# A change to a kernel

A Trainium2 kernel in Tile. Each change is traced through the code before it is run; then its result is given, and at the end why.

## The inputs

From the reference program:

~~~python
D_MODEL = 1024
BATCH = 1
SEQ = 512
DEPTH = 2
N_HEADS = 8
N_KV_HEADS = 2
HEAD_DIM = 64
GQA_GROUP = N_HEADS // N_KV_HEADS
ATTN_WIDTH = N_HEADS * HEAD_DIM
KV_WIDTH = N_KV_HEADS * HEAD_DIM
WINDOW = 128
BLOCK = 128
ROPE_THETA = 500000.0
ROT_DIM = HEAD_DIM // 4
POOL_SIZES = (2, 4, 8, 16)
POOL_WIDTH = D_MODEL // 2
POOL_GROUP = POOL_WIDTH // len(POOL_SIZES)
N_BRANCHES = 2
IN_WIDTH = ATTN_WIDTH + 2 * KV_WIDTH + POOL_WIDTH + N_BRANCHES * D_MODEL
D_FF = 2816
EPS = 1e-6
kernel_name = "hybrid_swa_pool_macaron_encoder"
_drawn_inputs = setup_inputs
def setup_inputs(seed: int = 0) -> dict:
    key = jax.random.key(seed)
    ks = jax.random.split(key, 22)
    L = DEPTH
    return {
        "x": jax.random.normal(ks[0], (BATCH, SEQ, D_MODEL), jnp.float32),
        "ffn1_norm": _gain(ks[1], (L, D_MODEL)),
        "ffn1_w1": _w(ks[2], (L, D_MODEL, D_FF), D_MODEL),
        "ffn1_w3": _w(ks[3], (L, D_MODEL, D_FF), D_MODEL),
        "ffn1_w2": _w(ks[4], (L, D_FF, D_MODEL), D_FF),
        "mix_norm": _gain(ks[5], (L, D_MODEL)),
        "w_in": _w(ks[6], (L, D_MODEL, IN_WIDTH), D_MODEL),
        "b_gate": 0.02 * jax.random.normal(ks[7], (L, N_BRANCHES * D_MODEL), jnp.float32),
        "attn_sink": 0.5 * jax.random.normal(ks[8], (L, N_HEADS), jnp.float32),
        "pool_w": _w(ks[9], (L, len(POOL_SIZES), POOL_GROUP, POOL_GROUP), POOL_GROUP),
        "pool_scale": _gain(ks[10], (L, POOL_WIDTH)),
        "w_branch_attn": _w(ks[11], (L, ATTN_WIDTH, D_MODEL), ATTN_WIDTH),
        "w_branch_pool": _w(ks[12], (L, POOL_WIDTH, D_MODEL), POOL_WIDTH),
        "w_out": _w(ks[13], (L, D_MODEL, D_MODEL), D_MODEL),
        "ffn2_norm": _gain(ks[14], (L, D_MODEL)),
        "ffn2_w1": _w(ks[15], (L, D_MODEL, D_FF), D_MODEL),
        "ffn2_w3": _w(ks[16], (L, D_MODEL, D_FF), D_MODEL),
        "ffn2_w2": _w(ks[17], (L, D_FF, D_MODEL), D_FF),
        "final_norm": _gain(ks[18], (D_MODEL,)),
    }
def setup_inputs(seed=0):
    import zlib
    import numpy as np
    out = dict(_drawn_inputs(seed))
    spreads = {}
    factors = {'b_gate': 8.0, 'attn_sink': 25.66}
    for name, (base, spread) in spreads.items():
        noise = np.random.default_rng([zlib.crc32(name.encode()), seed]).standard_normal(out[name].shape)
        drawn = base * np.exp(spread * noise) if base else spread * noise
        out[name] = __import__('jax').numpy.asarray(drawn.astype(out[name].dtype))
    for name, factor in factors.items():
        out[name] = (out[name] * factor).astype(out[name].dtype)
    return out
~~~

## The kernel

This version passes the check below. Parts that the changes do not touch are left out, as marked.

~~~python
from contextlib import ExitStack
import numpy as np
import concourse.bass as bass
import concourse.tile as tile
from concourse import mybir
from concourse._compat import with_exitstack
F32 = mybir.dt.float32
F32R = mybir.dt.float32r
AF = mybir.ActivationFunctionType
ALU = mybir.AluOpType
AX = mybir.AxisListType
PSUM = bass.MemoryType.PSUM
P = 128
D = 1024
S = 512
DEPTH = 2
KD = D // P
NT = S // P
H = 8
HD = 64
KVH = 2
GRP = H // KVH
AW = H * HD
KVW = KVH * HD
PW = D // 2
PG = 4
POOLS = (2, 4, 8, 16)
DFF = 2816
KF = DFF // P
ROT = HD // 4
HALF = ROT // 2
WINDOW = 128
# ... lines 33 to 42 stand in the diff
_COLS = {}
def _layout():
    _COLS["g1", 0] = (0, KD)
    _COLS["ident"] = (KD, P)
    at = KD + P
    for l in range(DEPTH):
        for name, n in (("g1", KD), ("gm", KD), ("g2", KD), ("bg", 2 * KD), ("ps", PG), ("sk", H)):
            if (name, l) not in _COLS:
                _COLS[name, l] = (at, n)
                at += n
    for name, n in (("cos", NT * HALF), ("sin", NT * HALF), ("ic", PG * 2 * HALF), ("mask", 3 * P)):
        _COLS[name] = (at, n)
        at += n
    return at
NCOLS = _layout()
@with_exitstack
def encoder_kernel(ctx, tc, x, vec, gfin, w1a, w3a, w2a, w_in, pool_w, w_ba, w_bp, w_out, w1b, w3b, w2b, out):
# ... lines 60 to 66 stand in the diff
    pp = ctx.enter_context(tc.tile_pool(name="pp", bufs=8, space=PSUM))
    counter = [0]
    def uniq(s):
        counter[0] += 1
# ... lines 71 to 80 stand in the diff
    first = KD + P
    nc.scalar.dma_start(out=vt[:, :first], in_=vec[:, :first])
    ones = cst.tile([P, P], F32R, name="ones")
    nc.vector.memset(f(ones), 1.0)
    warm = sm.tile([P, 1], F32, tag="warm", name="warm", bufs=1)
    nc.scalar.activation(warm, f(ones)[:, :1], AF.Sigmoid)
    identr = cst.tile([P, P], F32R, name="identr")
    def col(key, i=0, n=1):
        at = _COLS[key][0] + i
        return vt[:, at : at + n]
    ident = col("ident", 0, P)
    blank = tmp(F32R)
    nc.gpsimd.memset(f(blank), 0.0)
    idle = bank()
    for _ in range(WARM):
        nc.tensor.matmul(idle, lhsT=ones, rhs=blank, start=True, stop=True)
    nsk = cst.tile([P, DEPTH * H], F32, name="nsk")
    def tables():
        nc.scalar.dma_start(out=vt[:, first:], in_=vec[:, first:])
# ... lines 100 to 145 stand in the diff
    def ksteps(k0, k1, step=KC):
        return [(k, min(step, k1 - k)) for k in range(k0, k1, step)]
# ... lines 148 to 156 stand in the diff
                        piece(wsrc(w3, k, n, 0, 256))
# ... lines 158 to 170 stand in the diff
    C_KV, C_P, C_GA, C_GB = AW, AW + 2 * KVW, AW + 2 * KVW + PW, AW + 2 * KVW + PW + D
    for l in range(DEPTH):
        plan_ffn(w1a[l], w3a[l], w2a[l], l == 0, False)
        wi = w_in[l]
        for k, n in ksteps(0, KD, 2):
            piece(wsrc(wi, k, n, 0, 512))
        plan_pair(wi, C_KV)
        for c in range(2):
            plan_pair(wi, C_P + 256 * c)
        for c in range(4):
            plan_pair(wi, C_GA + 256 * c)
            if c == 3:
                piece([(0, P, (PG, P), pool_w[l].rearrange("g c d -> c g d"))])
        for c in range(4):
            if c == 0:
                for e in range(ATT_GB):
                    plan_pair(wi, C_GB + 256 * e)
            if c >= ATT_GB:
                plan_pair(wi, C_GB + 256 * c)
            piece(wsrc(w_bp[l], 0, 4, 256 * c, 256))
            rows = w_ba[l].rearrange("(g r d) c -> g d r c", g=KVH, r=GRP)
            piece([(g * HD, (g + 1) * HD, (GRP, 256), rows[g][:, :, 256 * c : 256 * (c + 1)]) for g in range(KVH)])
        for c in range(4):
            plan_pair(w_out[l], 256 * c)
        plan_ffn(w1b[l], w3b[l], w2b[l], False, l == DEPTH - 1)
    def mm3(ps, lh, ll, rh, rl, start, stop):
        nc.tensor.matmul(ps, lhsT=lh, rhs=rh, start=start, stop=False)
        nc.tensor.matmul(ps, lhsT=lh, rhs=rl, start=False, stop=False)
        nc.tensor.matmul(ps, lhsT=ll, rhs=rh, start=False, stop=stop)
    def pair(us, k0=0, k1=KD, between=None):
        ps = [bank(), bank()]
        for k, n in ksteps(k0, k1):
            wh, wl = weights()
            for j in range(n):
                if between is not None:
                    between()
                uh, ul = us[k + j - k0]
                for t in range(2):
                    c = slice(t * P, (t + 1) * P)
                    first, last = k + j == k0, k + j == k1 - 1
                    mm3(ps[t], wh[:, j, c], wl[:, j, c], uh, ul, first, last)
        return ps
# ... lines 213 to 225 stand in the diff
    class Norm:
        def __init__(self):
            self.acc = None
        def add(self, src, eng=None):
            if self.acc is None:
                self.acc = sm.tile([P, 512], F32, tag="acc", name=uniq("acc"), bufs=1)
                nc.scalar.activation(self.acc, src, AF.Square)
            else:
                sq = tmp()
                nc.scalar.activation(sq, src, AF.Square)
                (eng or nc.vector).tensor_tensor(out=self.acc, in0=self.acc, in1=sq, op=ALU.add)
        def split(self):
            self.h, self.l = tmp(F32R), tmp(F32R)
            split_sb(self.acc, self.h, self.l)
        def root(self, r, total, n):
            v, s, t = tmp()[:, :n], tmp()[:, :n], tmp()[:, :n]
            nc.vector.tensor_scalar(v, total, 1.0 / D, EPS, ALU.mult, ALU.add)
            nc.scalar.activation(s, v, AF.Sqrt)
            nc.vector.reciprocal(out=r, in_=s)
            nc.vector.tensor_tensor(out=t, in0=r, in1=r, op=ALU.mult)
            nc.vector.tensor_tensor(out=t, in0=t, in1=v, op=ALU.mult)
            nc.vector.tensor_scalar(t, t, -0.5, 1.5, ALU.mult, ALU.add)
            nc.vector.tensor_tensor(out=r, in0=r, in1=t, op=ALU.mult)
        def rows(self):
            ps = bank()
            nc.tensor.matmul(ps, lhsT=ones, rhs=self.h, start=True, stop=False)
            nc.tensor.matmul(ps, lhsT=ones, rhs=self.l, start=False, stop=True)
            r = sm.tile([P, 512], F32, tag="rrow", name=uniq("rrow"), bufs=1)
            self.root(r, ps, 512)
            return r
        def cols(self):
            ps = bank()
            for t in range(NT):
                c = slice(t * P, (t + 1) * P)
                nc.tensor.matmul(ps[:, 2 * t : 2 * t + 2], lhsT=self.h[:, c], rhs=ones[:, :2], start=True, stop=False)
                nc.tensor.matmul(ps[:, 2 * t : 2 * t + 2], lhsT=self.l[:, c], rhs=ones[:, :2], start=False, stop=True)
            r = sm.tile([P, NT], F32, tag="rcol", name=uniq("rcol"), bufs=2)
            self.root(r, ps[:, : 2 * NT].rearrange("p (t e) -> p t e", e=2)[:, :, 0], NT)
            return r
    xs = []
    for k in range(KD):
# ... lines 267 to 275 stand in the diff
        for k, n in ksteps(0, KD, 2):
# ... lines 277 to 283 stand in the diff
                uh, ul = us[k + j]
                for b in range(2):
                    for t in range(2):
                        c = slice(t * P, (t + 1) * P)
                        mm3(ps[b][t], w[b][0][:, j, c], w[b][1][:, j, c], uh, ul, k + j == 0, k + j == KD - 1)
        return us, norm, ps
    def residual(k, ps, scale, gain):
        if scale == 1.0:
            nc.vector.tensor_tensor(out=xs[k], in0=ps, in1=xs[k], op=ALU.add)
        else:
            nc.vector.scalar_tensor_tensor(out=xs[k], in0=ps, scalar=scale, in1=xs[k], op0=ALU.mult, op1=ALU.add)
        if gain is not None:
            u = gained(xs[k], col(gain, k))
# ... lines 297 to 303 stand in the diff
            ta = []
            for t in range(2):
                a = tmp()
                nc.vector.tensor_tensor(out=a, in0=p[t], in1=r, op=ALU.mult)
                s = tmp()
                nc.scalar.activation(s, a, AF.Sigmoid)
                nc.vector.tensor_tensor(out=a, in0=a, in1=s, op=ALU.mult)
                nc.vector.tensor_tensor(out=a, in0=a, in1=r, op=ALU.mult)
                ta.append(a)
            return ta
        def gated(p, ta, gs):
# ... lines 315 to 347 stand in the diff
        for e in range(2):
# ... lines 349 to 361 stand in the diff
        ps = [[bank() for _ in range(NT)] for _ in range(2)]
        for e in range(2):
            for k, n in ksteps(f0, f1 - KC, 2):
                wh, wl = weights()
                for j in range(n):
                    gh, gl = gs[k + j - f0]
                    for t in range(NT):
                        c = slice(t * P, (t + 1) * P)
                        mm3(ps[e][t], gh[:, c], gl[:, c], wh[:, j, :], wl[:, j, :], k + j == f0, False)
        tail = []
        for e in range(2):
            tail.append([w for _ in ksteps(f1 - KC, f1, 2) for w in weights()])
        for t in range(NT):
            c = slice(t * P, (t + 1) * P)
            ss = sm.tile([P, 2], F32, tag="ss", name=uniq("ss"))
            for e in range(2):
                for k in range(KC):
                    gh, gl = gs[f1 - KC + k - f0]
                    mm3(ps[e][t], gh[:, c], gl[:, c], *tail[e][k], False, k == KC - 1)
                v = xn[t][e]
                nc.vector.scalar_tensor_tensor(out=v, in0=ps[e][t], scalar=0.5, in1=v, op0=ALU.mult, op1=ALU.add)
                sq = tmp()
                nc.scalar.activation(sq, v, AF.Square, accum_out=ss[:, e : e + 1])
                nc.vector.tensor_tensor(out=v, in0=v, in1=gf[e], op=ALU.mult)
            tot, r = (sm.tile([P, 1], F32, tag=n, name=uniq(n)) for n in ("tot", "rf"))
            nc.vector.tensor_tensor(out=tot, in0=ss[:, 0:1], in1=ss[:, 1:2], op=ALU.add)
            Norm().root(r, tot, 1)
            nc.vector.tensor_scalar(xn[t][0], xn[t][0], r, None, ALU.mult)
            nc.sync.dma_start(out=out[c, :512], in_=xn[t][0])
            nc.scalar.activation(xn[t][1], xn[t][1], AF.Copy, scale=r)
            nc.scalar.dma_start(out=out[c, 512:], in_=xn[t][1])
    def mixer(l, us, norm, gain):
        norm.split()
        pq = [bank() for _ in range(NT)]
        for k, n in ksteps(0, KD, 2):
            wh, wl = weights()
            for j in range(n):
                uh, ul = us[k + j]
                for t in range(NT):
                    c = slice(t * P, (t + 1) * P)
                    first, last = k + j == 0, k + j == KD - 1
                    mm3(pq[t], uh[:, c], ul[:, c], wh[:, j, :], wl[:, j, :], first, last)
# ... lines 404 to 415 stand in the diff
            nc.vector.tensor_tensor(out=t2, in0=m[2], in1=m[3], op=ALU.add)
        qs = [[], []]
        for t in range(NT):
# ... lines 419 to 425 stand in the diff
                nc.vector.tensor_tensor(out=v[:, :, 1, :], in0=src, in1=f(v[:, :, 0, :]), op=ALU.subtract)
                qs[g].append(q)
        pk = [bank() for _ in range(NT)]
        for k, n in ksteps(0, KD):
            wh, wl = weights()
            for j in range(n):
                uh, ul = us[k + j]
                for t in range(NT):
# ... lines 434 to 441 stand in the diff
            for g in range(KVH):
                src = pk[t][:, P + g * HD : P + (g + 1) * HD]
                hi, lo = (vs[g][:, t * P + e * HD : t * P + (e + 1) * HD] for e in (g, 1 - g))
                nc.scalar.activation(hi, src, AF.Copy, scale=rc[:, t : t + 1])
                nc.vector.scalar_tensor_tensor(
                    out=lo, in0=src, scalar=rc[:, t : t + 1], in1=f(hi), op0=ALU.mult, op1=ALU.subtract
                )
        ks = []
        for t in range(NT):
# ... lines 451 to 457 stand in the diff
            for u in range(2):
                nc.vector.tensor_tensor(out=v[:, :, 1, u, :], in0=kv, in1=f(v[:, :, 0, u, :]), op=ALU.subtract)
            ks.append(q)
        pls, wins = [], []
        def finish(n):
            for _ in range(n):
                g = len(pls)
                w = POOLS[g]
                s, a = wins.pop(0)
                o = tmp()
                nc.vector.scalar_tensor_tensor(
                    out=o, in0=s[:, PAD : PAD + S], scalar=1.0 / w, in1=a[:, PAD : PAD + S], op0=ALU.mult, op1=ALU.subtract
                )
                e = w // 2
                for side, at in ((0, 0), (1, S - e)):
                    ic = col("ic", (g * 2 + side) * HALF, e)
                    z = sm.tile([P, HALF], F32, tag="edge", name=uniq("edge"), bufs=4)[:, :e]
                    nc.vector.tensor_tensor(out=z, in0=s[:, PAD + at : PAD + at + e], in1=ic, op=ALU.mult)
                    nc.vector.tensor_tensor(out=o[:, at : at + e], in0=z, in1=a[:, PAD + at : PAD + at + e], op=ALU.subtract)
                pls.append(split_sb(o))
        for c in range(2):
            ps = pair(us)
            if c == 0:
                r = norm.rows()
            for t in range(2):
                g = 2 * c + t
                w = POOLS[g]
                n = S + 2 * PAD
                a = tmp(n=n)
                nc.gpsimd.memset(a[:, :PAD], 0.0)
                nc.gpsimd.memset(a[:, PAD + S :], 0.0)
                nc.vector.tensor_tensor(out=a[:, PAD : PAD + S], in0=ps[t], in1=r, op=ALU.mult)
                s = a
                lo, hi = 1, n
                b = tmp(n=n)
                nc.gpsimd.tensor_tensor(out=b[:, lo:hi], in0=a[:, lo - 1 : hi - 1], in1=a[:, lo:hi], op=ALU.add)
                s = b
                m = 1
                while 2 * m < w:
                    lo, hi = lo + m, hi - m
                    b = tmp(n=n)
                    nc.gpsimd.tensor_tensor(out=b[:, lo:hi], in0=s[:, lo - m : hi - m], in1=s[:, lo + m : hi + m], op=ALU.add)
                    s, m = b, 2 * m
                wins.append((s, a))
            if c == 0:
                finish(2)
        kt = [[None, None], [None, None]]
        qt = [None] * H
        def turn_k(g, e):
            ps = bank()
# ... lines 508 to 532 stand in the diff
            q = qt[h][:, i * P : (i + 1) * P]
            keys = slice(j0 * P, j1 * P)
            nc.tensor.matmul(ps[:, :n], lhsT=q, rhs=kt[g][0][:, keys], start=True, stop=False)
# ... lines 536 to 542 stand in the diff
                scalar=LEAST,
                op0=ALU.add,
                op1=ALU.max,
                accum_out=live[h]["m"][:, i : i + 1],
            )
            if i == NT - 1:
                softmax(h)
        def softmax(h):
            m, nm, den, es, s = (live[h][n] for n in ("m", "nm", "den", "es", "s"))
            k = l * H + h
            nc.vector.tensor_scalar(nm, m, -(HD**-0.5), nsk[:, k : k + 1], ALU.mult, ALU.min)
# ... lines 554 to 560 stand in the diff
            nc.scalar.activation(es, nm, AF.Exp, bias=col(("sk", l), h))
            nc.vector.tensor_tensor(out=den, in0=den, in1=es, op=ALU.add)
# ... lines 563 to 569 stand in the diff
        def turn(h, z):
            j = order[z]
            s = live[h]["s"]
            i0, i1 = span(j)
# ... lines 574 to 582 stand in the diff
        def values(h):
            g, i4 = divmod(h, GRP)
            pts = live.pop(h)["pts"]
            po = bank()
            for z, j in enumerate(order):
                i0, i1 = span(j)
                n = (i1 - i0) * P
                q = slice(i0 * P, i1 * P)
                c = slice(j * P, (j + 1) * P)
                ph, pl = pts[z]
# ... lines 593 to 599 stand in the diff
            nc.vector.tensor_tensor(out=o, in0=po[rows, :], in1=o, op=ALU.add)
            live["out"] = nc.scalar.activation(at_h[i4][rows, :], o, AF.Copy)
            nc.vector.tensor_tensor(out=at_l[i4][rows, :], in0=o, in1=f(at_h[i4][rows, :]), op=ALU.subtract)
        heads = [g * GRP + i for i in range(GRP) for g in range(KVH)]
        steps = []
        for n in range(H + 2):
            if n == 0:
                steps += [(turn_k, 0, 0), (turn_k, 0, 1), (turn_q, heads[0]), (turn_k, 1, 0), (turn_k, 1, 1)]
            if n < H - 1:
                steps.append((turn_q, heads[n + 1]))
            if n < H:
                steps += [(scores, heads[n], i) for i in range(NT)]
            if 0 <= n - 2 < H:
                steps.append((values, heads[n - 2]))
            if 0 <= n - 1 < H:
                steps += [(turn, heads[n - 1], z) for z in range(NT)]
        total, slots, done = len(steps), (4 + ATT_GB) * KD - ATT_WAIT, [-ATT_WAIT, 0]
        def attend():
            done[0] += 1
            while done[1] * slots < done[0] * total and done[1] < total:
                fn, *a = steps[done[1]]
                fn(*a)
                done[1] += 1
        mix = []
        gates = []
# ... lines 625 to 631 stand in the diff
                with tc.issue_after(live["max"].ins):
                    finish(1)
            if c == 3:
                wh, wl = weights()
                for g in range(PG):
                    ps = bank()
                    mm3(ps, wh[:, g, :], wl[:, g, :], pls[g][0], pls[g][1], True, True)
# ... lines 639 to 645 stand in the diff
        for _ in range(ATT_GB):
            gate_b(attend)
        zs = []
        for c in range(4):
            if c >= ATT_GB:
                gate_b()
            with tc.issue_after(live["out"].ins):
                for t in range(2):
                    k = 2 * c + t
                    nc.scalar.activation(gbs[k], gbs[k], AF.Sigmoid, bias=col(("bg", l), KD + k))
                    nc.scalar.activation(gates[k], gates[k], AF.Sigmoid, bias=col(("bg", l), k))
            yp = pair(mix, 0, 4)
            for t in range(2):
                nc.vector.tensor_tensor(out=gbs[2 * c + t], in0=yp[t], in1=gbs[2 * c + t], op=ALU.mult)
            ya = pair(list(zip(at_h, at_l)), 0, 4)
            for t in range(2):
                a = gates[2 * c + t]
                nc.vector.tensor_tensor(out=a, in0=ya[t], in1=a, op=ALU.mult)
                nc.vector.tensor_tensor(out=a, in0=a, in1=gbs[2 * c + t], op=ALU.add)
                zs.append(split_sb(a))
        nx["us"], nx["norm"] = [], Norm()
        for c in range(4):
            ps = pair(zs)
            for t in range(2):
                residual(2 * c + t, ps[t], 1.0, gain)
        return nx["us"], nx["norm"]
# ... lines 672 to 681 stand in the diff
def _tables():
    freq = np.float32(1.0) / (np.float32(THETA) ** (np.arange(0, ROT, 2, dtype=np.float32) / np.float32(ROT)))
    ang = np.arange(S, dtype=np.float32)[:, None] * freq[None, :]
    fold = lambda a: a.reshape(NT, P, HALF).transpose(1, 0, 2).reshape(P, NT * HALF)
    ic = np.ones((PG, 2, HALF), np.float32)
    t = np.arange(S)
    for g, w in enumerate(POOLS):
        cnt = np.clip(t + w // 2, 0, S) - np.clip(t - w // 2, 0, S)
        ic[g, 0, : w // 2] = 1.0 / cnt[: w // 2]
        ic[g, 1, : w // 2] = 1.0 / cnt[S - w // 2 :]
    q = np.arange(P)[:, None]
    k = np.arange(3 * P)[None, :] - P
    mask = np.where(np.abs(q - k) <= WINDOW, 0.0, NEG)
    rows = np.broadcast_to(ic.reshape(1, -1), (P, PG * 2 * HALF))
    return [a.astype(np.float32) for a in (fold(np.cos(ang)), fold(np.sin(ang)), rows, mask)]
def kernel(**inputs):
    import concourse.bacc as _bacc
    import concourse.tile as _tile
    from concourse.bass_utils import run_bass_kernel_spmd as _run
# ... lines 701 to 703 left out
    for l in range(DEPTH):
        cols += [fold(a["ffn1_norm"][l])] if l else []
        cols += [fold(a[n][l]) for n in ("mix_norm", "ffn2_norm", "b_gate", "pool_scale")]
        cols.append(np.broadcast_to(a["attn_sink"][l][None, :], (P, H)))
    vec = np.ascontiguousarray(np.concatenate(cols + _tables(), axis=1))
    send = {"x": np.ascontiguousarray(a["x"].reshape(S, D).T), "vec": vec, "gfin": a["final_norm"]}
    send.update({n: a[n] for n in _WEIGHTS})
    nc = _bacc.Bacc("TRN2", target_bir_lowering=False, num_devices=1)
    arrays, args = {}, []
    for name, v in send.items():
        arrays[f"in_{name}_dram"] = v
        args.append(nc.dram_tensor(f"in_{name}_dram", v.shape, mybir.dt.from_np(v.dtype), kind="ExternalInput").ap())
    args.append(nc.dram_tensor("out_0_dram", (S, D), F32, kind="ExternalOutput").ap())
    with _tile.TileContext(nc) as tc:
        encoder_kernel(tc, *args)
    r = _run(nc, [arrays], core_ids=[0])
    return r.results[0]["out_0_dram"].reshape(1, S, D)
~~~

## The check

Each version is built for the chip and then run in the instruction-level simulator with its race detector on. The run must end, and the outputs must be finite and agree with the reference within bounds. A version can fail by a data race, a semaphore race, a deadlock, NaN or inf, wrong values, a read of memory that it has not written, or a refusal by the build. The simulator fills memory that was never written with NaN and refuses most reads of bytes that still belong to an earlier tile. Tile gives a tile its slot at its first write; tiles of one tag take their slots in the order in which the code first writes them, while other ready work may be reordered; a deadlock over slots is found when the kernel is built.

## Change 1, to the kernel above

~~~diff
--- before.py
+++ after.py
@@ -33,10 +33,15 @@
 THETA = 500000.0
 EPS = 1e-6
 PAD = 16
+HT = S // 2
+ACTS = 21
+RAWS = 9
+SPLITS = 4
 NEG = -1e30
 LEAST = -3e38
 KC = 4
-HALVES = ((0, 12), (12, 22))
+LEAD = 9
+PORTIONS = ((0, 6), (6, 14), (14, 22))
 ATT_WAIT = 4
 ATT_GB = 4
 WARM = 9
@@ -60,7 +65,7 @@
     nc = tc.nc
     cst = ctx.enter_context(tc.tile_pool(name="cst", bufs=1))
     xp = ctx.enter_context(tc.tile_pool(name="xp", bufs=1))
-    act = ctx.enter_context(tc.tile_pool(name="act", bufs=56))
+    act = ctx.enter_context(tc.tile_pool(name="act", bufs=ACTS))
     wp = ctx.enter_context(tc.tile_pool(name="wp", bufs=4))
     tp = ctx.enter_context(tc.tile_pool(name="tp", bufs=2))
     sm = ctx.enter_context(tc.tile_pool(name="sm", bufs=4))
@@ -71,10 +76,21 @@
         return f"{s}_{counter[0]}"
     def bank(shape=(P, 512)):
         return pp.tile(list(shape), F32, tag="bank", name=uniq("bank"))
-    def slot(dt=F32, n=512):
-        return act.tile([P, n], dt, tag="slot", name=uniq("slot"))
+    def big(dt=F32R):
+        return act.tile([P, 1024], dt, tag="big", name=uniq("big"))
+    def two(dt=F32R, pool=None):
+        t = (pool or big)(dt)
+        return t[:, :512], t[:, 512:]
+    pending = {}
+    def slot(dt=F32, key="any"):
+        if key in pending:
+            return pending.pop(key)
+        a, pending[key] = two(dt)
+        return a
+    def raw_tile(dt=F32):
+        return wp.tile([P, 1024], dt, tag="raw", name=uniq("raw"), bufs=RAWS)
     def tmp(dt=F32, n=512):
-        return tp.tile([P, n], dt, tag="tmp", name=uniq("tmp"), bufs=8)
+        return tp.tile([P, n], dt, tag="tmp", name=uniq("tmp"), bufs=10)
     def f(ap):
         return ap.bitcast(F32)
     vt = cst.tile([P, NCOLS], F32, name="vt")
@@ -100,46 +116,55 @@
         nc.vector.tensor_copy(out=identr, in_=ident)
         for l in range(DEPTH):
             nc.vector.tensor_scalar(nsk[:, l * H : (l + 1) * H], col(("sk", l), 0, H), -1.0, None, ALU.mult)
-    specs = []
+    uses = []
+    events = {}
     held = set()
-    state = {"load": 0, "split": 0, "use": 0}
-    raws, parts = {}, {}
-    LOAD_AHEAD, SPLIT_AHEAD = 4, 2
+    state = {"use": 0, "event": -LEAD}
+    raws, parts, loaded = {}, {}, set()
+    def event(at, fn, *args):
+        events.setdefault(max(at, -LEAD), []).append((fn, args))
     def piece(parts_of):
-        specs.append(parts_of)
-    def do_load(i):
-        raw = wp.tile([P, 1024], F32, tag="raw", name=uniq("raw"), bufs=3)
-        for lo, hi, shape, src in specs[i]:
+        i = len(uses)
+        uses.append(parts_of)
+        event(i - 4, do_load, i, parts_of)
+        event(i - 2, do_split, i)
+    def load(raw, parts_of):
+        for lo, hi, shape, src in parts_of:
             k, c = shape
             nc.sync.dma_start(out=raw[lo:hi, : k * c].rearrange("p (k c) -> p k c", k=k), in_=src)
-        raws[i] = raw
+    def do_load(i, parts_of):
+        if i not in loaded:
+            loaded.add(i)
+            raws[i] = raw_tile()
+            load(raws[i], parts_of)
     def do_split(i):
+        if i in parts:
+            return
         raw = raws.pop(i)
-        k, c = specs[i][0][2]
-        n = k * c
+        k, c = uses[i][0][2]
         if i in held:
             parts[i] = [split_sb(raw[:, j * c : (j + 1) * c]) for j in range(k)]
             return
-        wh = wp.tile([P, 1024], F32R, tag="wh", name=uniq("wh"), bufs=3)
-        wl = wp.tile([P, 1024], F32R, tag="wl", name=uniq("wl"), bufs=3)
+        halve(i, raw, k, c)
+    def halve(i, raw, k, c):
+        n = k * c
+        wh = wp.tile([P, 1024], F32R, tag="wh", name=uniq("wh"), bufs=SPLITS)
+        wl = wp.tile([P, 1024], F32R, tag="wl", name=uniq("wl"), bufs=SPLITS)
         nc.scalar.activation(wh[:, :n], raw[:, :n], AF.Copy)
         nc.vector.tensor_tensor(out=wl[:, :n], in0=raw[:, :n], in1=f(wh[:, :n]), op=ALU.subtract)
         parts[i] = (
             wh[:, :n].rearrange("p (k c) -> p k c", k=k),
             wl[:, :n].rearrange("p (k c) -> p k c", k=k),
         )
-    def ahead():
-        while state["load"] < min(len(specs), state["use"] + LOAD_AHEAD):
-            do_load(state["load"])
-            state["load"] += 1
-        while state["split"] < min(len(specs), state["use"] + SPLIT_AHEAD):
-            do_split(state["split"])
-            state["split"] += 1
+    def upto(i):
+        while state["event"] <= i:
+            for fn, args in events.pop(state["event"], []):
+                fn(*args)
+            state["event"] += 1
     def weights():
         i = state["use"]
-        ahead()
+        upto(i)
         state["use"] += 1
-        ahead()
         return parts.pop(i)
     def wsrc(w, k0, kn, c0, cn):
         return [(0, P, (kn, cn), w[k0 * P : (k0 + kn) * P, c0 : c0 + cn].rearrange("(k p) c -> p k c", p=P))]
@@ -148,9 +173,40 @@
     def plan_pair(w, c0, k0=0, k1=KD):
         for k, n in ksteps(k0, k1):
             piece(wsrc(w, k, n, c0, 256))
+    def plan_seven(w1, w3, c0):
+        i = len(uses)
+        uses.extend([None] * 7)
+        t = {}
+        def fetch(name, w, k):
+            t[name] = raw_tile()
+            load(t[name], wsrc(w, k, KC, c0, 256))
+        def combine(out, a, op, b):
+            if out not in t:
+                t[out] = raw_tile()
+            nc.vector.tensor_tensor(out=t[out], in0=t[a], in1=t[b], op=op)
+        def ready(j, name):
+            halve(i + j, t[name], KC, 256)
+        event(i - 8, fetch, "21", w3, 0)
+        event(i - 8, fetch, "22", w3, KC)
+        event(i - 7, fetch, "11", w1, 0)
+        event(i - 6, fetch, "12", w1, KC)
+        event(i - 4, combine, "s3", "11", ALU.subtract, "21")
+        event(i - 3, combine, "21", "21", ALU.add, "22")
+        event(i - 3, ready, 0, "11")
+        event(i - 2, combine, "11", "11", ALU.subtract, "21")
+        event(i - 1, ready, 1, "12")
+        event(i, ready, 2, "11")
+        event(i, combine, "12", "12", ALU.add, "11")
+        event(i + 1, ready, 3, "21")
+        event(i + 2, ready, 4, "s3")
+        event(i + 3, ready, 5, "12")
+        event(i + 4, ready, 6, "22")
     def plan_ffn(w1, w3, w2, first, last):
-        for f0, f1 in HALVES:
+        for f0, f1 in PORTIONS:
             for c in range(f0 // 2, f1 // 2):
+                if f0:
+                    plan_seven(w1, w3, c * 256)
+                    continue
                 if first and c == 0:
                     for k, n in ksteps(0, KD, 2):
                         piece(wsrc(w1, k, n, 0, 256))
@@ -158,13 +214,13 @@
                     continue
                 plan_pair(w1, c * 256)
                 plan_pair(w3, c * 256)
-            if last and f0:
+            if last and f1 == KF:
                 for k0, k1 in ((f0, f1 - KC), (f1 - KC, f1)):
                     for e in range(2):
                         for k, n in ksteps(k0, k1, 2):
                             piece(wsrc(w2, k, n, e * 512, 512))
                             if k1 == f1:
-                                held.add(len(specs) - 1)
+                                held.add(len(uses) - 1)
                 continue
             for d in range(KD // 2):
                 plan_pair(w2, d * 256, f0, f1)
@@ -213,13 +269,13 @@
     def turned(ps, half):
         nc.tensor.matmul(ps, lhsT=half, rhs=identr, start=True, stop=True)
     def split_sb(src, hi=None, lo=None):
-        hi = slot(F32R) if hi is None else hi
-        lo = slot(F32R) if lo is None else lo
+        if hi is None:
+            hi, lo = two()
         nc.scalar.activation(hi, src, AF.Copy)
         nc.vector.tensor_tensor(out=lo, in0=src, in1=f(hi), op=ALU.subtract)
         return hi, lo
     def gained(src, g):
-        hi, lo = slot(F32R), slot(F32R)
+        hi, lo = two()
         nc.scalar.activation(hi, src, AF.Copy, scale=g)
         nc.vector.scalar_tensor_tensor(out=lo, in0=src, scalar=g, in1=f(hi), op0=ALU.mult, op1=ALU.subtract)
         return hi, lo
@@ -267,9 +323,8 @@
         xs.append(xp.tile([P, 512], F32, name=f"x{k}"))
         nc.sync.dma_start(out=xs[k], in_=x[k * P : (k + 1) * P, :])
         if k % 2 == 0:
-            while state["load"] < (2, 2, 3, 3)[k // 2]:
-                do_load(state["load"])
-                state["load"] += 1
+            for i in range((2, 2, 3, 3)[k // 2]):
+                do_load(i, uses[i])
     def opening():
         us, norm = [], Norm()
         ps = [[bank(), bank()], [bank(), bank()]]
@@ -277,7 +332,7 @@
             for j in range(n):
                 us.append(gained(xs[k + j], col(("g1", 0), k + j)))
                 if j == 0:
-                    ahead()
+                    upto(state["use"])
             w = [weights(), weights()]
             for j in range(n):
                 norm.add(xs[k + j], nc.gpsimd)
@@ -297,7 +352,7 @@
             nx["us"].append(u)
             nx["norm"].add(xs[k])
     nx = {}
-    def ffn(us, norm, gain, ups=None):
+    def ffn(us, norm, g, gain, ups=None):
         r = None
         late = []
         def gate(p):
@@ -315,33 +370,137 @@
             for t in range(2):
                 nc.vector.tensor_tensor(out=ta[t], in0=p[t], in1=ta[t], op=ALU.mult)
                 gs.append(split_sb(ta[t]))
-        for hf, (f0, f1) in enumerate(HALVES):
-            last = hf == len(HALVES) - 1
+        for f0, f1 in PORTIONS:
+            last = f1 == KF
             gs = []
             for c in range(f0 // 2, f1 // 2):
-                if c == 0:
+                if f0:
+                    seven(forms, gs)
+                elif c == 0:
                     late = ups or [pair(us), pair(us)]
-                    continue
-                pa = pair(us)
-                if late:
+                elif c == 1:
+                    pa = pair(us)
                     norm.split()
                     r = norm.rows()
                     gated(late[1], gate(late[0]), gs)
-                    late = []
-                ta = gate(pa)
-                gated(pair(us), ta, gs)
-                if last and gain is None and c - f0 // 2 < NT:
-                    natural(c - f0 // 2)
+                    ta = gate(pa)
+                    gated(pair(us), ta, gs)
+                    forms, steps = factors(g, r)
+                else:
+                    ta = gate(pair(us, between=steps))
+                    gated(pair(us, between=steps), ta, gs)
             if last and gain is None:
+                for t in range(NT):
+                    natural(t)
                 closing(gs, f0, f1)
                 return None, None
             if last:
                 nx["us"], nx["norm"] = [], Norm()
             for d in range(KD // 2):
-                ps = pair(gs, f0, f1)
+                ps = pair(gs, f0, f1, None if f0 else steps)
+                if not f0 and d == KD // 2 - 1:
+                    steps(True)
                 for t in range(2):
                     residual(2 * d + t, ps[t], 0.5, gain if last else None)
         return nx["us"], nx["norm"]
+    def factors(g, r):
+        b = {}
+        forms = {}
+        def scaled(k, t):
+            n = f"{1 + k // KC}{1 + t}"
+            if n not in b:
+                b[n] = big()
+            c = slice(t * HT, (t + 1) * HT)
+            nc.vector.scalar_tensor_tensor(
+                out=f(b[n])[:, k % KC * HT : (k % KC + 1) * HT], in0=xs[k][:, c], scalar=col(g, k), in1=r[:, c],
+                op0=ALU.mult, op1=ALU.mult,
+            )
+        def combine(out, x, op, y):
+            if out not in b:
+                b[out] = big()
+            nc.vector.tensor_tensor(out=f(b[out]), in0=f(b[x]), in1=f(b[y]), op=op)
+        def ready(n):
+            hi, lo = big(), b.pop(n)
+            nc.scalar.activation(hi, f(lo), AF.Copy)
+            nc.vector.tensor_tensor(out=lo, in0=f(lo), in1=f(hi), op=ALU.subtract)
+            forms[n] = [v.rearrange("p (k c) -> p k c", k=KC) for v in (hi, lo)]
+        todo = [(scaled, k, t) for k in range(KD) for t in range(2)]
+        todo += [
+            (combine, "t1", "12", ALU.subtract, "11"),
+            (ready, "11"),
+            (combine, "t2", "t1", ALU.subtract, "22"),
+            (combine, "t4", "21", ALU.add, "t2"),
+            (ready, "21"),
+            (ready, "t2"),
+            (ready, "t1"),
+            (combine, "12", "22", ALU.subtract, "12"),
+            (ready, "12"),
+            (ready, "22"),
+            (ready, "t4"),
+        ]
+        first = len(todo) - 11
+        calls = [0]
+        def steps(rest=False):
+            calls[0] += 1
+            n = calls[0] - 1
+            for _ in range(len(todo) if rest else 1 if n < 16 or n % 2 else 0):
+                if todo:
+                    fn, *a = todo.pop(0)
+                    fn(*a)
+        return forms, steps
+    def seven(forms, gs):
+        def product(ps, b, start):
+            wh, wl = weights()
+            bh, bl = forms[b]
+            for k in range(KC):
+                for t in range(2):
+                    c = slice(t * P, (t + 1) * P)
+                    o = ps[:, t * HT : (t + 1) * HT]
+                    last = k == KC - 1
+                    nc.tensor.matmul(
+                        o, lhsT=wh[:, k, c], rhs=bh[:, k, :], start=start and k + t == 0, stop=False, skip_group_check=True
+                    )
+                    nc.tensor.matmul(o, lhsT=wh[:, k, c], rhs=bl[:, k, :], start=False, stop=False, skip_group_check=True)
+                    nc.tensor.matmul(o, lhsT=wl[:, k, c], rhs=bh[:, k, :], start=False, stop=last, skip_group_check=True)
+        def kept(ps):
+            v = tmp()
+            nc.scalar.activation(v, ps, AF.Copy)
+            return v
+        def silu(a):
+            s = tmp()
+            nc.scalar.activation(s, a, AF.Sigmoid)
+            nc.vector.tensor_tensor(out=a, in0=a, in1=s, op=ALU.mult)
+        gh, gl = (big().rearrange("p (s h c) -> p s h c", s=2, h=2) for _ in range(2))
+        def hidden(h, v):
+            src, hi, lo = v.rearrange("p (s c) -> p s c", s=2), gh[:, :, h, :], gl[:, :, h, :]
+            nc.scalar.activation(hi, src, AF.Copy)
+            nc.vector.tensor_tensor(out=lo, in0=src, in1=f(hi), op=ALU.subtract)
+        x, y, z = bank(), bank(), bank()
+        product(x, "11", True)
+        p1 = kept(x)
+        product(z, "21", True)
+        a1 = tmp()
+        nc.vector.tensor_tensor(out=a1, in0=z, in1=p1, op=ALU.add)
+        silu(a1)
+        product(x, "t2", False)
+        u2 = kept(x)
+        product(y, "t1", True)
+        p5 = kept(y)
+        product(x, "12", False)
+        u3 = kept(x)
+        b2 = p5
+        nc.vector.tensor_tensor(out=b2, in0=u3, in1=p5, op=ALU.add)
+        product(y, "22", False)
+        a2 = u2
+        nc.vector.tensor_tensor(out=a2, in0=y, in1=u2, op=ALU.add)
+        silu(a2)
+        product(x, "t4", False)
+        nc.vector.tensor_tensor(out=a1, in0=x, in1=a1, op=ALU.mult)
+        hidden(0, a1)
+        nc.vector.tensor_tensor(out=b2, in0=b2, in1=a2, op=ALU.mult)
+        hidden(1, b2)
+        for s in range(2):
+            gs.append(tuple(v[:, s, :, :].rearrange("p h c -> p (h c)") for v in (gh, gl)))
     xn, gf = [], []
     def natural(t):
         halves = []
@@ -349,13 +508,13 @@
             ps = bank()
             for k in range(KD // 2):
                 nc.tensor.transpose(ps[:, k * P : (k + 1) * P], xs[e * (KD // 2) + k][:, t * P : (t + 1) * P], ident)
-            v = slot()
+            v = slot(key="xn")
             nc.scalar.activation(v, ps, AF.Copy)
             halves.append(v)
         xn.append(halves)
         if t == 0:
             for e in range(2):
-                v = slot()
+                v = slot(key="gf")
                 nc.sync.dma_start(out=v, in_=gfin[e * 512 : (e + 1) * 512].partition_broadcast(P))
                 gf.append(v)
     def closing(gs, f0, f1):
@@ -404,12 +563,12 @@
         rc = norm.cols()
         qn = []
         for t in range(NT):
-            q = slot()
+            q = slot(key="qn")
             nc.scalar.activation(q, pq[t], AF.Copy, scale=rc[:, t : t + 1])
             qn.append(q)
         def rope(view, n, c, s):
             t1, t2 = view[:, :, :HALF], view[:, :, HALF:ROT]
-            m = [sm.tile([P, 8, HALF], F32, tag="rope", name=uniq("rope"), bufs=8)[:, :n, :] for _ in range(4)]
+            m = [sm.tile([P, 8, HALF], F32, tag="rope", name=uniq("rope"), bufs=10)[:, :n, :] for _ in range(4)]
             for o, a, b in ((m[0], t1, c), (m[1], t2, s), (m[2], t2, c), (m[3], t1, s)):
                 nc.vector.tensor_tensor(out=o, in0=a, in1=b, op=ALU.mult)
             nc.vector.tensor_tensor(out=t1, in0=m[0], in1=m[1], op=ALU.subtract)
@@ -419,7 +578,7 @@
             tabs = [col(n, t * HALF, HALF)[:, None, :].broadcast_to([P, H, HALF]) for n in ("cos", "sin")]
             rope(qn[t].rearrange("p (h d) -> p h d", h=H), H, *tabs)
             for g in range(KVH):
-                q = slot(F32R)
+                q = slot(F32R, f"qs{g}")
                 v = q.rearrange("p (h e d) -> p h e d", h=GRP, e=2)
                 src = qn[t].rearrange("p (h d) -> p h d", h=H)[:, g * GRP : (g + 1) * GRP, :]
                 nc.scalar.activation(v[:, :, 0, :], src, AF.Copy)
@@ -434,8 +593,8 @@
                     c = slice(t * P, (t + 1) * P)
                     first, last = k + j == 0, k + j == KD - 1
                     mm3(pk[t][:, :256], uh[:, c], ul[:, c], wh[:, j, :], wl[:, j, :], first, last)
-        kn = slot()
-        vs = [slot(F32R) for _ in range(KVH)]
+        kn = tmp()
+        vs = two()
         for t in range(NT):
             c = slice(t * P, (t + 1) * P)
             nc.scalar.activation(kn[:, c], pk[t][:, :P], AF.Copy, scale=rc[:, t : t + 1])
@@ -451,7 +610,7 @@
             kv = kn[:, t * P : (t + 1) * P].rearrange("p (g d) -> p g d", g=KVH)
             tabs = [col(n, t * HALF, HALF)[:, None, :].broadcast_to([P, KVH, HALF]) for n in ("cos", "sin")]
             rope(kv, KVH, *tabs)
-            q = slot(F32R)
+            q = slot(F32R, "ks")
             v = q.rearrange("p (g e u d) -> p g e u d", g=KVH, e=2, u=2)
             for u in range(2):
                 nc.scalar.activation(v[:, :, 0, u, :], kv, AF.Copy)
@@ -508,25 +667,28 @@
             for t in range(NT):
                 at = (g * 2 + e) * P
                 turned(ps[:, t * P : (t + 1) * P], ks[t][:, at : at + P])
-            kt[g][e] = slot(F32R)
+            kt[g][e] = slot(F32R, "kt")
             nc.scalar.activation(kt[g][e], ps, AF.Copy)
         def turn_q(h):
             g, i = divmod(h, GRP)
             ps = bank()
             for t in range(NT):
                 turned(ps[:, t * P : (t + 1) * P], qs[g][t][:, i * P : (i + 1) * P])
-            qt[h] = slot(F32R)
+            qt[h] = slot(F32R, "qt")
             nc.scalar.activation(qt[h], ps, AF.Copy)
-        offs = {1: 0, 2: 384, 0: 768, 3: 1024}
+        offs = {1: (0, 0), 2: (0, 384), 0: (1, 0), 3: (1, 256)}
         at_h, at_l = [None] * GRP, [None] * GRP
         live = {}
+        def block(s, i, at, n):
+            part, o = offs[i]
+            return s[part][:, o + at : o + at + n]
         def span(i):
             return max(0, i - 1), min(NT, i + 2)
         def scores(h, i):
             g = h // GRP
             if i == 0:
                 live[h] = {n: sm.tile([P, NT], F32, tag=n, name=uniq(n)) for n in ("m", "nm", "den", "es")}
-                live[h]["s"] = tp.tile([P, 1280], F32, tag="s", name=uniq("s"), bufs=2)
+                live[h]["s"] = raw_tile(), tmp()
             j0, j1 = span(i)
             n = (j1 - j0) * P
             ps = bank()
@@ -536,7 +698,7 @@
             nc.tensor.matmul(ps[:, :n], lhsT=q, rhs=kt[g][1][:, keys], start=False, stop=True)
             at = 0 if i else P
             live["max"] = nc.vector.tensor_tensor_reduce(
-                out=live[h]["s"][:, offs[i] : offs[i] + n],
+                out=block(live[h]["s"], i, 0, n),
                 in0=ps[:, :n],
                 in1=col("mask", at, n),
                 scale=1.0,
@@ -554,7 +716,7 @@
             for i in range(NT):
                 j0, j1 = span(i)
                 n = (j1 - j0) * P
-                v = s[:, offs[i] : offs[i] + n]
+                v = block(s, i, 0, n)
                 nc.scalar.activation(
                     v, v, AF.Exp, bias=nm[:, i : i + 1], scale=HD**-0.5, accum_out=den[:, i : i + 1]
                 )
@@ -563,7 +725,7 @@
             nc.vector.reciprocal(out=den, in_=den)
             for i in range(NT):
                 j0, j1 = span(i)
-                v = s[:, offs[i] : offs[i] + (j1 - j0) * P]
+                v = block(s, i, 0, (j1 - j0) * P)
                 nc.vector.tensor_scalar(v, v, den[:, i : i + 1], None, ALU.mult)
             live[h] = {"s": s, "pts": []}
         order = (0, 3, 1, 2)
@@ -574,9 +736,9 @@
             n = (i1 - i0) * P
             ps = bank()
             for i in range(i0, i1):
-                at = offs[i] + (j - span(i)[0]) * P
-                nc.tensor.transpose(ps[:, (i - i0) * P : (i - i0 + 1) * P], s[:, at : at + P], ident)
-            ph, pl = slot(F32R), slot(F32R)
+                at = (j - span(i)[0]) * P
+                nc.tensor.transpose(ps[:, (i - i0) * P : (i - i0 + 1) * P], block(s, i, at, P), ident)
+            ph, pl = two()
             nc.scalar.activation(ph[:, :n], ps[:, :n], AF.Copy)
             nc.vector.tensor_tensor(out=pl[:, :n], in0=ps[:, :n], in1=f(ph[:, :n]), op=ALU.subtract)
             live[h]["pts"].append((ph, pl))
@@ -593,7 +755,7 @@
                 nc.tensor.matmul(po[:, q], lhsT=vs[g][:, c], rhs=ph[:, :n], start=z == 0, stop=False)
                 nc.tensor.matmul(po[:, q], lhsT=vs[g][:, c], rhs=pl[:, :n], start=False, stop=z == NT - 1)
             if at_h[i4] is None:
-                at_h[i4], at_l[i4] = slot(F32R), slot(F32R)
+                at_h[i4], at_l[i4] = two(F32R, raw_tile)
             rows, rest = (slice(e * HD, (e + 1) * HD) for e in (g, 1 - g))
             o = tmp()[rows, :]
             nc.scalar.activation(o, po[rest, :], AF.Copy)
@@ -625,7 +787,7 @@
         for c in range(4):
             ps = pair(us, between=attend)
             for t in range(2):
-                y = slot()
+                y = slot(key="y")
                 nc.vector.tensor_tensor(out=y, in0=ps[t], in1=r, op=ALU.mult)
                 gates.append(y)
             if c in (1, 2):
@@ -639,7 +801,7 @@
                     mix.append(gained(ps, col(("ps", l), g)))
         def gate_b(between=None):
             for p in pair(us, between=between):
-                a = slot()
+                a = slot(key="gb")
                 nc.vector.tensor_tensor(out=a, in0=p, in1=r, op=ALU.mult)
                 gbs.append(a)
         gbs = []
@@ -672,10 +834,10 @@
     us, norm, ups = opening()
     tables()
     for l in range(DEPTH):
-        us, norm = ffn(us, norm, ("gm", l), ups)
+        us, norm = ffn(us, norm, ("g1", l), ("gm", l), ups)
         ups = None
         us, norm = mixer(l, us, norm, ("g2", l))
-        us, norm = ffn(us, norm, ("g1", l + 1) if l + 1 < DEPTH else None)
+        us, norm = ffn(us, norm, ("g2", l), ("g1", l + 1) if l + 1 < DEPTH else None)
 _WEIGHTS = [
     "ffn1_w1", "ffn1_w3", "ffn1_w2", "w_in", "pool_w", "w_branch_attn", "w_branch_pool", "w_out", "ffn2_w1", "ffn2_w3", "ffn2_w2",
 ]
~~~

### Trace

1. Hunks in order.
 - Constants: HT=256, ACTS=21, RAWS=9, SPLITS=4, LEAD=9; PORTIONS (0,6),(6,14),(14,22) replace HALVES.
 - Pool `act`: 56 slots of 2 KiB become 21 `big` slots of 4 KiB; `two()` gives both halves of one, `slot(key)` one half. `raw` goes to 9 slots, `tmp` to 10.
 - Weight loader: an event table replaces load/split counters; `wh`/`wl` go from 3 to 4.
 - `plan_seven`: weight combinations for seven products per pair of column blocks.
 - `split_sb` and `gained` take `two()`; the early x loads call `do_load`.
 - `ffn`: three portions, `factors` and `seven`; banks x, y, z.
 - `closing`, mixer: keyed halves for xn, gf, qn, qs, ks, kt, qt, y, gb; `s` becomes a raw tile plus a tmp; `at_h`/`at_l` move to raw.
 - The layer loop passes the gain key.

2. Space. raw 9×4096=36864; wh+wl 32768; big 21×4096=86016; tmp 10×2176=21760; xp 16384; cst about 4064; sm about 8000. The sum is about 205900 bytes against about 208 KiB (212992). It fits, with about 7 KiB over.

3. Is the seven-product algebra right? With A11,A12 from w1 and A21,A22 from w3, the pieces in order are A11, A12, A11-S1 = -S2, S1, S3, S4 = A12-S2, A22. The partners used are "11", "21", "t2" = -T2, "t1", "12" = B22-B12, "22", "t4" = B21-T2 = -T4. x gathers P1, P1+P6, +P7, then -P4; y holds P5, then P5+P3. So a1 = P1+P2 (gate, left), b2 = U3+P5 (up, right), a2 = P5+P3+U2 (gate, right), and the last x is the up, left. All four blocks agree.

4. PSUM flags. `start=start and k + t == 0` clears the whole bank once; the t=1 columns find clear bits and overwrite, and later matmuls add. The Trainium skill's PSUM page states exactly that for `first_mm` and disjoint columns. `product(x,"t2",False)` after a read adds onto set bits. Closed.

5. Do the forms read xs before the residual changes it? In c=2 two pairs make 16 calls of `steps`, with n<16, so all 16 `scaled` are emitted there, before the first residual. The remaining 11 entries meet 12 odd n in 24 calls, and `steps(True)` covers any rest. Closed.

6. Event table. `ready 0` at i-3 precedes `combine "11"` at i-2; `ready 1 "12"` at i-1 precedes the change of "12" at i. A split at i-2 follows its load at i-4. `upto(i)` runs before `parts.pop(i)`. Order holds.

7. Big slots in the ffn. Portion 0 peaks at 14 form tiles plus 6 of gs = 20. In portion 1 the 14 form tiles stay live for portion 2, and four `seven` calls write 2 tiles each: 14+8 = 22 > 21. Is that fatal? The last `gl` waits for a free slot. The down matmuls on k=6..9 for all four d could run ahead: 8 banks hold the sums, and wh holds d0b, d1b, d2b, d3a = 4. That would free the tiles of c=3 and c=4. So this overrun has a possible way out by reordering, and does not decide alone.

8. Big slots in the mixer. After the pool projections the following are live.
 - us: 8 tiles (one `two()` each), read by every gate pair up to the last `gate_b`.
 - qs: 4 tiles, read until the last `turn_q`.
 - vs: 1. pls: 2 (`finish(2)`). ks: 2, dead after the four `turn_k`.

9. Attend schedule. Total steps: 4+8+32+8+32 = 84; slots = 64-4 = 60; `done` starts at -4. After c=0 (8 calls) done[0]=4, so 6 steps; after c=1 done[0]=12, so 17 steps; after c=2 done[0]=20, so 28 steps. Steps 1-5 are turn_k and turn_q, 6 turn_q, 7-10 scores, 11 turn_q, 12-15 scores, 16-19 turn, 20 turn_q, 21-24 scores, 25 values, 26-29 turn.

10. Count at the end of c=1's pair: us 8, qs 4, vs 1, pls 2, kt 2, qt 1 (heads 2 and 3 in order; the first qt tile died with step 15), y 1, pts 2 (steps 16, 17). That is 21, every slot. The next first writes in code order are `y` of c=1 (a new tile), the `split_sb` of `finish(1)`, then the ph/pl of steps 18 and 19.

11. Can reordering free slots here, as in step 7? The matmuls of `values` (step 25) on z=0 and z=1 may run early into `po`, which releases those two pts tiles. y of c=1 and the third pls then take them. The count is us 8, qs 4, vs 1, pls 3, kt 2, qt 1, y 2 = 21 again, and step 18's ph has no slot.

12. Can any of those 21 be freed without another big tile?
 - qs: needs the remaining `turn_q`; step 30 opens a new qt tile, which comes after steps 18, 19 and 26-29 in the tag's order.
 - vs, kt: needed by later heads.
 - qt: the head at index 3 is scored in steps 31-34. pls: read in c=3 only. y: read after attention.
 - us: needs all remaining gate pairs.

 The banks bar running ahead. Steps 18 and 19 hold 2 (their drains need ph/pl), c=2's pair holds 2 (its drain needs y), `po` holds 1 (z=2 and z=3 are missing), and steps 26, 27, 28 hold 3. That is all 8. Step 29, the next bank in order, comes before c=3's banks and before steps 31-34, so neither can begin. Scores 21-24 and turn_q 20 drain, but release no big tile.

13. Would the old pool have met this? It had 56 half slots, equal to 28 such tiles. The same point needs 21 plus pts 4 = 25, which fits. The cut to 21 tiles removes that room; moving `at_h`/`at_l` to raw does not help at c=1, since no `values` has yet written them.

14. Other places. The keyed halves come in even counts (xn 8, gf 2, qn 4, qs 4 per group, ks 4, kt 4, qt 8, y 8, gb 8), so no half leaks between layers. `offs` blocks: 384+384 = 768 in raw, 256+256 = 512 in tmp; in bounds.

15. Weighing. Arithmetic, flags, order of xs reads and space hold. The ffn overrun in step 7 is possible trouble only. The mixer overrun in steps 10-12 has no way out: step 18's ph waits for a big slot, whose holders all wait on tiles later in the same order or on banks held by the blocked turns. The forecast is a deadlock over slots, found when the kernel is built.

Verdict before the run: it deadlocks (chance of passing: 9 in 100).

### Result

The version deadlocked.

~~~text
DeadlockException: Deadlock detected!
Tile big_667_4253 (needed by I-4254, InstActivation from kernel.py::742) is waiting for a slot of tag 'big' of pool 'act' (bufs=21); all of that tag's slots are held by big_446_3132, big_448_3138, big_458_3207, big_460_3214, big_470_3283, big_472_3290, big_482_3359, big_484_3366, big_515_3536, big_516_3539, big_525_3566, big_526_3569, big_542_3699, big_582_3876, big_586_3887, big_613_4017, big_618_4049, big_621_4075, big_638_4143, big_656_4227, big_660_4238.
Tile bank_703_4413 (needed by I-4414, InstMatmult from kernel.py::740) is waiting for a slot of tag 'bank' of pool 'pp' (bufs=8); all of that tag's slots are held by bank_661_4241, bank_662_4242, bank_666_4249, bank_668_4256, bank_684_4339, bank_687_4354, bank_689_4366, bank_691_4378.
If the tiles on a line above must be live at the same time, raise bufs= for their tag or give some of them another tag.
  line 879, in kernel: with _tile.TileContext(nc) as tc:
~~~

## Trying a fix

Steps 10 to 12 found it: `big_667` is an attention `ph, pl = two()` at kernel.py::742, with all 21 `big` slots held; `bank_703` finds all 8 banks held. A repair should lower simultaneous demand: `bufs=` alone cannot, since only one more tile fits (step 2) and later gates would add more tiles.

~~~diff
--- before.py
+++ after.py
@@ -35,5 +35,5 @@
 PAD = 16
 HT = S // 2
-ACTS = 21
+ACTS = 22
 RAWS = 9
 SPLITS = 4
@@ -743,16 +743,20 @@
             nc.vector.tensor_tensor(out=pl[:, :n], in0=ps[:, :n], in1=f(ph[:, :n]), op=ALU.subtract)
             live[h]["pts"].append((ph, pl))
-        def values(h):
+        def values(h, z):
             g, i4 = divmod(h, GRP)
-            pts = live.pop(h)["pts"]
-            po = bank()
-            for z, j in enumerate(order):
-                i0, i1 = span(j)
-                n = (i1 - i0) * P
-                q = slice(i0 * P, i1 * P)
-                c = slice(j * P, (j + 1) * P)
-                ph, pl = pts[z]
-                nc.tensor.matmul(po[:, q], lhsT=vs[g][:, c], rhs=ph[:, :n], start=z == 0, stop=False)
-                nc.tensor.matmul(po[:, q], lhsT=vs[g][:, c], rhs=pl[:, :n], start=False, stop=z == NT - 1)
+            if z == 0:
+                live[h]["po"] = bank()
+            po = live[h]["po"]
+            j = order[z]
+            i0, i1 = span(j)
+            n = (i1 - i0) * P
+            q = slice(i0 * P, i1 * P)
+            c = slice(j * P, (j + 1) * P)
+            ph, pl = live[h]["pts"][z]
+            nc.tensor.matmul(po[:, q], lhsT=vs[g][:, c], rhs=ph[:, :n], start=z == 0, stop=False)
+            nc.tensor.matmul(po[:, q], lhsT=vs[g][:, c], rhs=pl[:, :n], start=False, stop=z == NT - 1)
+            if z < NT - 1:
+                return
+            live.pop(h)
             if at_h[i4] is None:
                 at_h[i4], at_l[i4] = two(F32R, raw_tile)
@@ -763,18 +767,12 @@
             live["out"] = nc.scalar.activation(at_h[i4][rows, :], o, AF.Copy)
             nc.vector.tensor_tensor(out=at_l[i4][rows, :], in0=o, in1=f(at_h[i4][rows, :]), op=ALU.subtract)
-        heads = [g * GRP + i for i in range(GRP) for g in range(KVH)]
-        steps = []
-        for n in range(H + 2):
-            if n == 0:
-                steps += [(turn_k, 0, 0), (turn_k, 0, 1), (turn_q, heads[0]), (turn_k, 1, 0), (turn_k, 1, 1)]
-            if n < H - 1:
-                steps.append((turn_q, heads[n + 1]))
+        steps = [(turn_k, g, e) for g in range(KVH) for e in range(2)]
+        steps += [(turn_q, h) for h in range(H)]
+        for n in range(H + 1):
             if n < H:
-                steps += [(scores, heads[n], i) for i in range(NT)]
-            if 0 <= n - 2 < H:
-                steps.append((values, heads[n - 2]))
-            if 0 <= n - 1 < H:
-                steps += [(turn, heads[n - 1], z) for z in range(NT)]
-        total, slots, done = len(steps), (4 + ATT_GB) * KD - ATT_WAIT, [-ATT_WAIT, 0]
+                steps += [(scores, n, i) for i in range(NT)]
+            if n > 0:
+                steps += [(fn, n - 1, z) for z in range(NT) for fn in (turn, values)]
+        total, slots, done = len(steps), (2 + ATT_GB) * KD - ATT_WAIT, [-ATT_WAIT, 0]
         def attend():
             done[0] += 1
~~~

Using each `ph`/`pl` tile at once, turning all queries first and spreading 108 steps over 44 calls keeps the mixer at 20 `big` tiles in code order. Twenty-two slots also cover the 22 of step 7. Space rises by 4096 to about 209996 of about 212,800 bytes. `po` stays open across four turns, costing one bank. The main risks are the space estimate and a later fault that the deadlock hid. Chance of passing: 80 in 100.

The patched version was refused by the build.

~~~text
DOES NOT COMPILE: [INTERNAL_ERROR] [NCC_INLA001] Unhandled exception with message: === BIR verification failed ===
Reason: Instruction output is consumed by FP32r matmult I-930 but is not rounded to FP32r
Instruction: I-518
Opcode: TensorScalarPtr
Instruction Source: (TensorScalarPtr: I-518)Source Kernel "kernel:"File "kernel.py",line 414
Output index: 0
Argument AP:
Access Pattern: [[1024,128],[1,256]]
Offset: 0
Memory Location: {big_95_517}@SB<0,41056>(128x4096)#Internal DebugInfo: <big_95_517||[128, 1024]>
[cut]
~~~

### A second try, on top of the first

The slot deadlock is gone; a second fault it hid now shows. The message, cut after its first frames, says that I-518, a TensorScalarPtr at line 414, writes 256 columns of `big_95_517` unrounded, though FP32r matmult I-930 consumes that tile. This is `scaled`: it writes `out=f(b[n])[...]`, `HT` being 256. Later `ready` takes `hi, lo = big(), b.pop(n)` and puts the rounded remainder over the same tile, which `seven` gives to the matmuls as `bl`. The later rounded write evidently does not excuse the earlier one. `combine` has the same slip in `out=f(b[out])`. Rounding the factors themselves would lose their low parts. The repair needs plain F32 tiles for factors and a separate FP32r tile for each remainder; the other printed `big` splits already write F32R.

~~~diff
--- before.py
+++ after.py
@@ -410,18 +410,18 @@
             n = f"{1 + k // KC}{1 + t}"
             if n not in b:
-                b[n] = big()
+                b[n] = big(F32)
             c = slice(t * HT, (t + 1) * HT)
             nc.vector.scalar_tensor_tensor(
-                out=f(b[n])[:, k % KC * HT : (k % KC + 1) * HT], in0=xs[k][:, c], scalar=col(g, k), in1=r[:, c],
+                out=b[n][:, k % KC * HT : (k % KC + 1) * HT], in0=xs[k][:, c], scalar=col(g, k), in1=r[:, c],
                 op0=ALU.mult, op1=ALU.mult,
             )
         def combine(out, x, op, y):
             if out not in b:
-                b[out] = big()
-            nc.vector.tensor_tensor(out=f(b[out]), in0=f(b[x]), in1=f(b[y]), op=op)
+                b[out] = big(F32)
+            nc.vector.tensor_tensor(out=b[out], in0=b[x], in1=b[y], op=op)
         def ready(n):
-            hi, lo = big(), b.pop(n)
-            nc.scalar.activation(hi, f(lo), AF.Copy)
-            nc.vector.tensor_tensor(out=lo, in0=f(lo), in1=f(hi), op=ALU.subtract)
+            src, hi, lo = b.pop(n), big(), big()
+            nc.scalar.activation(hi, src, AF.Copy)
+            nc.vector.tensor_tensor(out=lo, in0=src, in1=f(hi), op=ALU.subtract)
             forms[n] = [v.rearrange("p (k c) -> p k c", k=KC) for v in (hi, lo)]
         todo = [(scaled, k, t) for k in range(KD) for t in range(2)]
~~~

Tiles read by FP32r matmuls now receive only F32R writes from these helpers. Each `ready` briefly holds one tile more: at the last, 12 finished form tiles, one factor, two new tiles and 6 of `gs` make 21, within 22. Later the peak stays 14 + 8 = 22. Space does not change. The simulator has yet to see the new attention order and the seven-product sums, so a hidden numerical or PSUM fault remains possible. Chance of passing: 82 in 100.

The patched version passed the check.

The run confirms the repair in the check, though not on a chip; no run tested 22 slots, the reordering or the pace alone. Both faults are cured. The second repair meets the build's rule without changing the values computed: in the refused version, too, `ready` wrote the rounded remainder over the whole tile before `seven` read it. The last two `gate_b` pairs lose their overlap with attention, and heads no longer alternate groups. "`bufs=` alone cannot" was not tested. "across four turns" should be three: `po` opens after a head's first `turn`. No other printed place needs mending.

## Why change 1 failed

The rule that decides the deadlock comes from the check's description: tiles of one tag are first written in code order, so a waiting `big` tile cannot be passed by a later one. Before the change, 56 half slots held 28 such pairs.

The second fault has its own rule, shown by the build's message: a tile that an FP32r matmul reads must have every earlier computed output into it rounded to FP32r, even one that a rounded write later replaces. The printed F32 memsets of `ones` and `blank` pass, so the rule is shown for computed outputs. The old `ffn` kept it by splitting into fresh F32R tiles through `split_sb`; the change's `factors` reused the factor's own tile for the remainder.

On a chip. The build stops while the instructions are being ordered, so no program exists and nothing reaches a chip.

The trace in hindsight. Steps 8 to 12 decided the deadlock, and they hold: 84 steps over 60 slots give 6, 17 and 28 steps after the first three gate pairs, and the live tiles come to 21.

Step 7 left the FFN's 14+8 = 22 tiles open. The first message belongs to a mixer, so the FFN before it likely got through by reordering. The patched version has 22 slots for them and was built, so step 2's sum leaves room for one tile more.

The trace tested the algebra and order of `factors`, but not the dtype of each write into a tile that a matmul reads. That fault showed only once the deadlock was gone.

To carry over. When a tile pool shrinks and pairs of tiles become one, count the live tiles at each first write in code order, including interleaved work. Then check whether any holder can be freed without a later tile of that tag or a held PSUM bank. Check too that a tile read by an FP32r matmul takes no unrounded computed result, even one overwritten later.
